# A change to a kernel

A Trainium2 kernel in Tile. Each change is traced through the code before it is run; then its result is given, and at the end why.

## The inputs

From the reference program:

~~~python
D_MODEL = 1024
BATCH = 1
SEQ = 1024
DEPTH = 1
CHUNK = 64
D_MIX = 2 * D_MODEL
SSD_WIDTH = D_MIX // 2
SSD_HEAD_DIM = 64
SSD_HEADS = SSD_WIDTH // SSD_HEAD_DIM
SSD_GROUPS = 2
SSD_STATE = 128
SSD_CONV = 4
SSD_XBC = SSD_WIDTH + 2 * SSD_GROUPS * SSD_STATE
ML_WIDTH = D_MIX - SSD_WIDTH
ML_HEADS = 8
ML_HEAD_DIM = ML_WIDTH // ML_HEADS
ML_CONV = 4
IN_COLS = (SSD_WIDTH + SSD_XBC + SSD_HEADS) + (4 * ML_WIDTH + 2 * ML_HEADS)
MOE_GROUPS = 4
EXPERTS_PER_GROUP = 8
N_EXPERTS = MOE_GROUPS * EXPERTS_PER_GROUP
TOP_K = 2
D_EXPERT = D_MODEL // 2
EPS = 1e-6
STAB_INIT = -1e30
HY_WIDTH = 512
HY_GROUPS = 8
HY_ORDER = 2
HY_EMB = 33
HY_BANDS = (HY_EMB - 1) // 2
HY_FILT_HIDDEN = 64
HY_FAST_DECAY = 0.3
HY_SLOW_DECAY = 1.5
HY_DECAY_TARGET = 1e-2
HY_MAX_DECAY = math.log(HY_DECAY_TARGET) / HY_FAST_DECAY
HY_MIN_DECAY = math.log(HY_DECAY_TARGET) / HY_SLOW_DECAY
HY_COLS = 3 * HY_WIDTH
RW_WIDTH = 512
RW_HEAD = 64
RW_HEADS = RW_WIDTH // RW_HEAD
RW_LORA_W = 64
def setup_inputs(seed=0):
    out = dict(first_inputs(seed))
    for name, value in second_inputs(seed + 1).items():
        if name != "x":
            out[name + "_2"] = value
    return out
def setup_inputs(seed=0):
    import zlib
    import numpy as np
    out = dict(_drawn_inputs(seed))
    spreads = {}
    factors = {'ssd_norm_w': 2.738,
     'ml_conv_b': 3.201,
     'ml_i_bias': 64.0,
     'ml_norm_w': 3.235,
     'router_g_b': 13.501,
     'router_e_b': 4.642,
     'rw_w2_2': 5.351,
     'rw_a0_2': 8.0,
     'rw_k_k_2': 25.177,
     'rw_k_a_2': 4.755,
     'rw_gn_w_2': 8.0,
     'rw_gn_b_2': 30.002,
     'ln1_b_2': 2.794,
     'ln2_b_2': 2.881,
     'norm2_w': 2.953,
     'hy_conv_b_2': 3.834,
     'hy_sin_freq_2': 3.174}
    for name, (base, spread) in spreads.items():
        noise = np.random.default_rng([zlib.crc32(name.encode()), seed]).standard_normal(out[name].shape)
        drawn = base * np.exp(spread * noise) if base else spread * noise
        out[name] = __import__('jax').numpy.asarray(drawn.astype(out[name].dtype))
    for name, factor in factors.items():
        out[name] = (out[name] * factor).astype(out[name].dtype)
    return out
~~~

## The kernel

This version passes the check below. Parts that the changes do not touch are left out, as marked.

~~~python
import math
from contextlib import ExitStack
import concourse.bass as bass
import concourse.tile as tile
from concourse import mybir
import concourse._compat as _compat
def _quiet(msg, *args, **kwargs):
    pass
_compat.warn_once_per_call_stack = _quiet
_compat.log.warn_once_per_call_stack = _quiet
try:
    bass.log.warn_once_per_call_stack = _quiet
# ... lines 13 to 21 left out
PSUM = bass.MemoryType.PSUM
DRAM = bass.MemoryType.DRAM
P = 128
D = 1024
L = 1024
# ... lines 27 to 36 left out
class Kern:
# ... lines 38 to 90 left out
    def split(self, h, l, raw, scale=None, eng=None):
# ... lines 92 to 106 left out
    def strassen(self, pg, fr, wr, p, load, operand, first, tok=False, nC=3, pool=()):
# ... lines 108 to 110 left out
        if tok:
            half = lambda x: x
# ... lines 113 to 115 left out
        else:
            half = lambda x: x.rearrange("p k (m c) -> p k m c", m=2)
# ... lines 118 to 169 left out
        for _ in range(3):
# ... lines 171 to 174 left out
    def rstd1(self, pool, var, eps, name, scale=1.0):
# ... lines 176 to 182 left out
        for _ in range(3):
# ... lines 184 to 194 left out
    def block1(self):
# ... lines 196 to 198 left out
        xs_d, z_d, v_d, o_d, y_d, yn_d = (dt_(n) for n in ("xs_d", "z_d", "v_d", "o_d", "y_d", "yn_d"))
# ... lines 200 to 211 left out
        with ExitStack() as cA:
            pst = cA.enter_context(tc.tile_pool(reuse_waits="tile", name="pst1", bufs=1, space=PSUM))
            pg = cA.enter_context(tc.tile_pool(reuse_waits="tile", name="pg", bufs=2, space=PSUM))
            with ExitStack() as cB:
                psm = cB.enter_context(tc.tile_pool(reuse_waits="tile", name="psm", bufs=1, space=PSUM))
                gm = self.ahead.enter_context(tc.tile_pool(reuse_waits="tile", name="gates2", bufs=1, side="right"))
                gt = gm.tile([P, GATES], F32, name="gates")
# ... lines 219 to 226 left out
                sp = cS.enter_context(tc.tile_pool(reuse_waits="tile", name="ssd", bufs=2, side="right"))
# ... lines 228 to 330 left out
    def in_1(self, w_in, xs_d, z_d, v_d, o_d, bc_d, q_d, k_d, g_d):
        nc, tc, I = self.nc, self.tc, self.I
        with ExitStack() as cB:
# ... lines 334 to 340 left out
            with tc.tile_pool(reuse_waits="tile", name="xload", bufs=1, side="right") as xp:
# ... lines 342 to 352 left out
                for g in ((0, 1), (2, 3), (4, 5, 6, 7)):
# ... lines 354 to 358 left out
                    for n, c in enumerate(g):
# ... lines 360 to 384 left out
            def products(c0, tok, first=False):
# ... lines 386 to 393 left out
                for blocks, Cs in self.strassen(pg, fr, wr, p, load, operand, first, tok, 4, (4, 5, 3)):
                    if later:
                        later.pop(0)()
                    yield blocks, Cs
            def tokmajor(c0, dst, gate=0, first=False):
                for _, Cs in products(c0, True, first):
                    pass
                for m, C in enumerate(Cs):
                    for j in range(2):
                        pending.append(lambda C=C[:, j], t0=j * 512 + m * 256, j=j: stored(C, j, dst[t0:t0 + 256], gate))
            def stored(C, j, dst, gate):
                if gate == 2:
                    nc.scalar.activation(C, C, AF.Tanh, scale=0.5)
                elif gate == 1:
                    th = us[:, j]
                    nc.scalar.activation(th, C, AF.Tanh, scale=0.5)
                    nc.vector.scalar_tensor_tensor(C, th, 1.0, C, op0=ALU.add, op1=ALU.mult)
                nc.scalar.dma_start(dst.rearrange("(t p) n -> p t n", p=P), C.rearrange("p (t n) -> p t n", t=2))
            tokmajor(0, z_d[:, :512], 1, True)
            us = xr.tile([P, 2, L], F32, name="u", tag="x12")
            with tc.tile_pool(reuse_waits="tile", name="conv", bufs=1, side="right") as tp:
                cw = tp.tile([P, 28, 4], F32, name="cw")
                cb = tp.tile([P, 28], F32, name="cb")
# ... lines 417 to 423 left out
                def conv_silu(x, ct):
                    u = us[:, ct % 2]
                    nc.scalar.activation(u, x, AF.Identity, bias=cb[:, ct:ct + 1], scale=cw[:, ct, 3:4])
                    for j in (1, 2, 3):
                        nc.vector.scalar_tensor_tensor(u[:, j:], x[:, :L - j], cw[:, ct, 3 - j:4 - j], u[:, j:],
                                                       op0=ALU.mult, op1=ALU.add)
                    nc.scalar.activation(x, u, AF.Tanh)
# ... lines 431 to 447 left out
                def chmajor(g):
                    for _, Cs in products(1024 + 512 * g if g < 3 else 2576 + 512 * (g - 3), False):
                        pass
                    for m, C in enumerate(Cs):
                        for i in range(2):
                            pending.append(lambda ct=g * 4 + m * 2 + i, x=C[:, i]: convolved(ct, x))
                tok = iter([(512, z_d[:, 512:], 1), (4624, v_d[:, :512]), (4624 + 512, v_d[:, 512:]),
                            (5648, o_d[:, :512], 2), (5648 + 512, o_d[:, 512:], 2)])
                def gates():
                    gt = p.tile([P, 2, L], F32, name="gt", tag="sC", bufs=4)
                    wg = us[:, 1, :256].rearrange("p (k c) -> p k c", c=32)
                    for o, c0 in ((0, 2560), (16, 6672)):
                        nc.sync.dma_start(wg[:, :, o:o + 16], w_in[:, c0:c0 + 16].rearrange("(k p) c -> p k c", p=P))
                    w = wr.tile([P, 2, 4, 256], F32R, name="sw")
                    wh, wl = (w[:, i, 0].rearrange("p (k c) -> p k c", c=32) for i in range(2))
                    self.split(wh, wl, wg)
                    graw = us[:32, 0]
                    for j, ops in enumerate((((1, 0), (2, 1)), ((5, 0), (1, 0), (3, 1)))):
                        ps = pg.tile([P, 512], F32, name="g", tag="g")
                        self.mm3(ps[:32], [(wh[:, i * 4 + k], wl[:, i * 4 + k], X[o][0][:, k], X[o][1][:, k])
                                           for o, i in ops for k in range(4)])
                        nc.scalar.copy(graw[:, j * 512:j * 512 + 512], ps[:32])
                    pt = psm.tile([P, NT, 32], F32, name="ptg", tag="s")
                    for c in range(NT):
                        nc.tensor.transpose(pt[:, c], graw[:, c * P:(c + 1) * P], self.ident[:32, :32])
                    flat = gt.rearrange("p a b -> p (a b)")
                    self.ssd_gates(self.carve(flat), self.carve(us[:, 1]), psm, pt)
                    nc.sync.dma_start(g_d, flat[:, :GATES])
                for g in range(7):
                    chmajor(g)
                    if g in (0, 1, 2, 4):
                        tokmajor(*next(tok))
                    if g == 5:
                        gates()
                tokmajor(*next(tok))
# ... lines 483 to 500 left out
        X = t2([NT, 24])
# ... lines 502 to 521 left out
        self.S = [None, None]
    def softplus(self, t, X, shape):
# ... lines 524 to 526 left out
        nc.scalar.activation(e, e, AF.Exp, scale=-1.0)
# ... lines 528 to 538 left out
        nc.vector.tensor_scalar(s, X, 0.0, None, op0=ALU.max)
        nc.vector.scalar_tensor_tensor(p, p, 2.0, s, op0=ALU.mult, op1=ALU.add)
        return p
    def ssd_chunk(self, sp, psm, c, bc_d, xs_d, z_d, y_d):
# ... lines 543 to 546 left out
        for g in range(2):
# ... lines 548 to 552 left out
            nc.sync.dma_start(z, z_d[tok, cs])
# ... lines 554 to 602 left out
            nc.scalar.activation(yf, yf, AF.Copy, scale=r)
            nc.sync.dma_start(y_d[tok, cs], yf)
    def mlstm_gates(self, gp, mgt, psm):
# ... lines 606 to 608 left out
        iT = t1([8, L], "iT")
        lT = t1([8, L], "lT")
# ... lines 611 to 639 left out
        for i, src in enumerate((a, inter, mt, wc)):
# ... lines 641 to 660 left out
    def mlstm_chunk(self, mp, psm, c, q_d, k_d, v_d, yn_d):
# ... lines 662 to 674 left out
        C = self.C
        Cn = mp.tile([P, 8, 129], F32, name="Cn") if c < NT - 1 else None
        for h0, n in ((0, 3), (3, 3), (6, 2)):
# ... lines 678 to 700 left out
            if Cn is not None:
# ... lines 702 to 705 left out
                for j in range(n):
                    nc.scalar.activation(kw[:, j], kt[:, j], AF.Copy, scale=self.mg[:, 3, c, h0 + j:h0 + j + 1])
# ... lines 708 to 731 left out
        for h in range(8):
            nc.scalar.activation(y[:, h], nd[:, h, :128], AF.Identity, bias=mb[:, h:h + 1], scale=den[:, h:h + 1])
# ... lines 734 to 746 left out
    def route(self, rq, rp, psm):
# ... lines 748 to 767 left out
        g = t1([P, 2, NT], "gate")
# ... lines 769 to 852 left out
    def expert(self, ep, psm, pst, pg, gi, gate, wg, wu, wd, next_raw):
        nc = self.nc
        X = ep.tile([P, D], F32, name="X")
        nc.gpsimd.memset(X, 0.0)
        nc.gpsimd.indirect_dma_start(out=X, out_offset=None, in_=self.h2_d,
                                     in_offset=bass.IndirectOffsetOnAxis(ap=gi, axis=0),
                                     bounds_check=L - 1, oob_is_err=False)
# ... lines 860 to 874 left out
        yield
        pgu = []
        for w in (wg, wu):
            ps = psm.tile([P, 512], F32, name="pgu", tag="s")
            for q in range(4):
                h, l = wload(w, q)
                for k in range(2):
                    for i, (a, b) in enumerate(((XTh, h), (XTh, l), (XTl, h))):
# ... lines 883 to 885 left out
            yield
        th = ep.tile([P, 512], F32, name="eth", bufs=1)
        nc.scalar.activation(th, pgu[0], AF.Tanh, scale=0.5)
# ... lines 889 to 896 left out
        yield
        py = pg.tile([P, D], F32, name="g", tag="g")
        for q in range(4):
            h, l = wload(wd, q, True)
            for half in range(2):
                sl = slice(half * 512, half * 512 + 512)
                for i, (a, b) in enumerate(((Hh, h), (Hh, l), (Hl, h))):
                    nc.tensor.matmul(py[:, sl], a[:, q], b[:, sl], start=q == 0 and i == 0, stop=q == 3 and i == 2)
        Y = ep.tile([P, D], F32, name="Y", bufs=1)
        nc.scalar.activation(Y, py, AF.Copy, scale=gate)
        nc.gpsimd.indirect_dma_start(out=self.x1_d, out_offset=bass.IndirectOffsetOnAxis(ap=gi, axis=0),
                                     in_=Y, in_offset=None, bounds_check=L - 1, oob_is_err=False,
                                     compute_op=ALU.add)
        yield
    def moe(self):
# ... lines 912 to 914 left out
        with ExitStack() as cD:
# ... lines 916 to 927 left out
            def next_raw(_):
# ... lines 929 to 939 left out
            def start(e):
                x = self.expert(ep, psm, pst, pg, self.idx[:, e:e + 1], self.gcol[:, e:e + 1],
                                *(w[e] for w in W), next_raw)
                next(x)
                return x
            for e in range(32):
                if e == 8:
                    ring, turn = own, 0
                    self.ahead.close()
                    cF = self.fill_pools = ExitStack()
# ... lines 950 to 953 left out
                if e >= 8:
                    next(fill, None)
# ... lines 956 to 958 left out
                next(now)
                if e:
                    next(last)
                next(now)
                if e:
                    next(last)
                last, now = now, ahead
            next(last)
            next(last)
            n = nc.values_load(self.nov[0:1, self.NOV:], min_val=0, max_val=self.NOV,
                               skip_runtime_bounds_check_because=why)
            with tc.If(n > 0):
                with tc.For_i(0, n, 1) as i:
# ... lines 972 to 995 left out
                    for _ in self.expert(ep, psm, pst, pg, ix, gc,
                                         *(w[bass.ds(e, 1)].rearrange("o k c -> (o k) c") for w in W), next_over):
                        pass
        self.dump("h2", self.h2_d)
    def combine(self, xh, xl):
        nc, tc, I = self.nc, self.tc, self.I
        with ExitStack() as c0:
# ... lines 1003 to 1026 left out
    def transpose_split(self, psm, x, xh, xl, c, tag="s"):
# ... lines 1028 to 1034 left out
    def hyena_filters(self, psm, p, w):
# ... lines 1036 to 1039 left out
        feats = w.tile([33, L], F32, name="feats", tag="hA", bufs=1)
        nc.sync.dma_start(feats, T["c_feats"])
        fw = [p.tile([n, 64], F32, name=f"fw{i}") for i, n in enumerate((33, 64, 64))]
# ... lines 1043 to 1057 left out
        for i in range(3):
            a = w.tile([64, L], F32, name="fa", tag="HR", bufs=1)
            n = w.tile([64, L], F32, name="fn", tag="HS", bufs=1)
            for half in range(2):
                sl = slice(half * 512, half * 512 + 512)
# ... lines 1063 to 1071 left out
            h = w.tile([64, L], F32, name="fh", tag="hA", bufs=1)
            nc.scalar.activation(h, a, AF.Sin)
            yield
# ... lines 1075 to 1078 left out
        for o in range(2):
            for half in range(2):
                ch = slice(half * 256, half * 256 + 256)
# ... lines 1082 to 1087 left out
                for b in range(8):
                    win = w.tile([P, 256], F32, name="win")
                    nc.scalar.activation(win, delt[:, ch], AF.Exp, scale=tcol[:, b:b + 1])
# ... lines 1091 to 1103 left out
                    if b % 2:
                        yield
                for kb in range(2):
                    HR = w.tile([P, 4, 256], F32, name="HR", bufs=1)
                    ab, ch_ = self.dft(psm, w, Fh, Fl, sp, kb, "C")
                    _, d = self.dft(psm, w, Fh, Fl, sp, kb, "S", (1,))
# ... lines 1110 to 1114 left out
                    yield
# ... lines 1116 to 1118 left out
                for kb in range(2):
                    HS = w.tile([P, 4, 256], F32, name="HS", bufs=1)
                    ef, gd = self.dft(psm, w, Fh, Fl, sp, kb, "S")
                    _, h_ = self.dft(psm, w, Fh, Fl, sp, kb, "C", (1,))
# ... lines 1123 to 1127 left out
                    yield
# ... lines 1129 to 1140 left out
    def dft(self, psm, w, Fh, Fl, z, kb, kind, rs=(0, 1)):
# ... lines 1142 to 1147 left out
        for up in (0, 2):
            ps = psm.tile([P, n, 256], F32, name="dps", tag="s")
            for i, r in enumerate(rs):
# ... lines 1151 to 1160 left out
    def block2(self, load_x2):
# ... lines 1162 to 1164 left out
        x1_t = dt_([2, P, 4, 512], "hx1_t")
        x2_T = dt_([512, L], "hx2_T")
        tg_d = dt_([2048, L], "tg_d")
        S = {n: dt_(sh, n) for n, sh in (
            ("X", [2, 16, P, 8, P]), ("SC", [2, 16, P, 4, 2 * P]),
            ("NA", [2, 64, 16, 8, 64]), ("H", [4, P, 32, 32]), ("HT", [4, P, 32, 32]),
            ("vt", [L, 512]), ("rkv", [4, 512, L]), ("bv", [512, L]), ("g", [512, L]),
            ("ytok", [2, L, 512]), ("yr", [512, L]))}
        rp = self.b2p = self.stack.enter_context(tc.tile_pool(reuse_waits="tile", name="b2", bufs=1))
        self.WS = rp.tile([64, 2, 8, 16], F32, name="WS")
        with ExitStack() as cA:
            hp = cA.enter_context(tc.tile_pool(reuse_waits="tile", name="x2T", bufs=1))
            xh = hp.tile([P, 8, L], F32R, name="x2h")
            xl = hp.tile([P, 8, L], F32R, name="x2l")
            load_x2(xh, xl)
            for _ in self.fill:
                pass
            self.fill_pools.close()
            wp = cA.enter_context(tc.tile_pool(reuse_waits="tile", name="w2", bufs=2))
            tp = cA.enter_context(tc.tile_pool(reuse_waits="tile", name="cv2", bufs=2))
            pg = cA.enter_context(tc.tile_pool(reuse_waits="tile", name="pg4", bufs=3, space=PSUM))
            w_in = I["w_in_2"][0]
            cT = ExitStack()
            pst = cT.enter_context(tc.tile_pool(reuse_waits="tile", name="pst", bufs=1, space=PSUM))
            cp_ = ExitStack()
            psm = cp_.enter_context(tc.tile_pool(reuse_waits="tile", name="psm4", bufs=2, space=PSUM))
            ri = cp_.enter_context(tc.tile_pool(reuse_waits="tile", name="rwi", bufs=1))
            rk = cp_.enter_context(tc.tile_pool(reuse_waits="tile", name="rwk", bufs=1))
# ... lines 1193 to 1201 left out
            def proj(c0):
                raw = wp.tile([P, 8, P], F32, name="raw2", bufs=2)
                nc.scalar.dma_start(raw, w_in[:, c0:c0 + P].rearrange("(k p) c -> p k c", p=P))
                wh = wp.tile([P, 8, P], F32R, name="wh2")
                wl = wp.tile([P, 8, P], F32R, name="wl2")
                self.split(wh, wl, raw)
                for sl in (slice(0, 512), slice(512, L)):
                    ps = pg.tile([P, 512], F32, name="g", tag="g")
                    self.mm3(ps, [(wh[:, k], wl[:, k], xh[:, k, sl], xl[:, k, sl]) for k in range(8)])
                    yield sl, ps
            def mix3(i):
                dst = tp.tile([P, L], F32, name="cv")
                ed = tp.tile([P, 1], F32, name="edge")
                add = nc.vector.scalar_tensor_tensor
                before, this, after = (ct[:, i, n:n + 1] for n in range(3))
                for sl, ps in proj(i * P if i < 12 else 1536 + (i - 12) * P):
                    a, b = sl.start, sl.stop
                    nc.scalar.activation(dst[:, sl], ps, AF.Identity, bias=ct[:, i, 3:4], scale=this)
# ... lines 1220 to 1227 left out
            self.rwkv_prep(rk, ri, tp, psm, pst, mix3, S)
            cp_.close()
            cTab = ExitStack()
            tab2 = cTab.enter_context(tc.tile_pool(reuse_waits="tile", name="tab2", bufs=1, side="right"))
            cTab1 = ExitStack()
            tab1 = cTab1.enter_context(tc.tile_pool(reuse_waits="tile", name="tab1", bufs=1, side="right"))
            for i in range(12):
                cv = mix3(i)
                if i >= 8:
                    nc.scalar.dma_start(x2_T[(i - 8) * P:(i - 7) * P], cv)
                    continue
                for mb in range(2):
                    pt = pst.tile([P, 4, P], F32, name="pt")
                    for r in range(4):
                        nc.tensor.transpose(pt[:, r], cv[:, mb * 512:mb * 512 + 512].rearrange(
                            "p (m r) -> p r m", r=4)[:, r], self.ident)
                    ev = tp.tile([P, 4, P], F32, name="cev", bufs=1)
                    nc.scalar.copy(ev, pt)
                    nc.scalar.dma_start((v_t if i < 4 else x1_t)[mb][:, :, (i % 4) * P:(i % 4 + 1) * P], ev)
            cT.close()
            c1 = ExitStack()
            psr = c1.enter_context(tc.tile_pool(reuse_waits="tile", name="psr", bufs=1, space=PSUM, side="right"))
            rc = c1.enter_context(tc.tile_pool(reuse_waits="tile", name="rwc", bufs=2, side="right"))
            FG = [pool.tile([P, 2, 4, 2, 256], F32, name=n + "f") for pool, n in ((tab1, "c_dft"), (tab2, "c_idft"))]
            for t, n in zip(FG, ("c_dft", "c_idft")):
                for b in range(2):
                    nc.sync.dma_start(t[:, b], self.const_in[n][:, b])
            self.SV, self.chain_y = [], []
            for d in range(2):
# ... lines 1257 to 1269 stand in the diff
            c2.callback(cTab1.close)
            cH = c2.enter_context(ExitStack())
            psm = cH.enter_context(tc.tile_pool(reuse_waits="tile", name="psh", bufs=3, space=PSUM))
            hyp = cH.enter_context(tc.tile_pool(reuse_waits="tile", name="hyp", bufs=2))
            hyw = cH.enter_context(tc.tile_pool(reuse_waits="tile", name="hyw", bufs=2))
            cN = c2.enter_context(ExitStack())
            psn = cN.enter_context(tc.tile_pool(reuse_waits="tile", name="psn", bufs=1, space=PSUM))
            yt = cN.enter_context(tc.tile_pool(reuse_waits="tile", name="ynt", bufs=1))
# ... lines 1278 to 1284 stand in the diff
                if c >= 10 and c % 2 == 0:
                    next(norm)
                    next(norm)
            c1.close()
            next(norm)
# ... lines 1290 to 1295 stand in the diff
            cH.close()
            cTab.close()
            self.block2_out(S["yr"], m_d, tg_d)
    def rwkv_prep(self, rk, ri, tp, psm, pst, mix3, S):
        nc, I = self.nc, self.I
        col = lambda name, ap, n=4: self._cols(rk, name, ap, n)
        w0 = rk.tile([P, 2, 4], F32, name="w0")
        a0 = rk.tile([P, 2, 4], F32, name="a0")
        w2 = rk.tile([P, 512], F32, name="rw2")
        a2 = rk.tile([P, 512], F32, name="ra2")
        for d in range(2):
# ... lines 1307 to 1330 left out
        for d, (at, ra, sk, rk_) in enumerate((((jm[up], ALU.is_gt), (jm[up], ALU.is_ge), (jm[dn], ALU.is_gt), (jm[dn], ALU.is_ge)),
# ... lines 1332 to 1343 left out
        tw = rk.tile([P, L], F32, name="tw")
        wa = rk.tile([P, L], F32, name="wa")
        nc.scalar.activation(tw, mix3(12 + 12), AF.Tanh)
        nc.gpsimd.tensor_copy(wa, mix3(12 + 13))
        gd = mix3(12 + 14)
        nc.scalar.activation(gd, gd, AF.Tanh, scale=0.5)
        nc.vector.tensor_scalar(gd, gd, 0.5, 0.5, op0=ALU.mult, op1=ALU.add)
        for j in range(4):
            for half in range(2):
                sl = slice(half * 512, half * 512 + 512)
                ps = psm.tile([P, 512], F32, name="gps", tag="s")
                nc.tensor.matmul(ps, g2[:, j * P:(j + 1) * P], gd[:, sl], start=True, stop=True)
                ev = tp.tile([P, 512], F32, name="cev", bufs=1)
# ... lines 1357 to 1361 left out
        def normalised(k, j):
            kk = rk.tile([P, L], F32, name="kkn")
            nc.vector.tensor_scalar(kk, k, kkw[:, j:j + 1], None, op0=ALU.mult)
            pn = pst.tile([P, 8, 2], F32, name="pn", tag="pt")
            for half in range(2):
                sq = tp.tile([P, 512], F32, name="sq", tag="cev", bufs=1)
                nc.scalar.activation(sq, kk[:, half * 512:half * 512 + 512], AF.Square)
                for t in range(4):
                    nc.tensor.matmul(pn[:, half * 4 + t], sq[:, t * P:(t + 1) * P], sel, start=True, stop=True)
# ... lines 1371 to 1373 left out
            for half in range(2):
                sl = slice(half * 512, half * 512 + 512)
                pr = pst.tile([2, 4, P], F32, name="pr", tag="pt")
                for t in range(4):
                    nc.tensor.transpose(pr[:, t], rs[:, half * 4 + t], self.ident)
                rr_ = tp.tile([2, 512], F32, name="rsr", tag="cev", bufs=1)
# ... lines 1380 to 1384 left out
        def inputs(j):
            js = slice(j * P, (j + 1) * P)
            for i in (1, 0, 2):
                cv = mix3(12 + 4 * i + j)
                nc.scalar.dma_start(S["rkv"][i, js], cv)
                if i == 1:
                    normalised(cv, j)
            for q in range(2):
                pt = pst.tile([P, 4, P], F32, name="pt", tag="pt")
                for t in range(4):
                    nc.tensor.transpose(pt[:, t], cv[:, (q * 4 + t) * P:(q * 4 + t + 1) * P], self.ident)
                ev = tp.tile([P, 4, P], F32, name="cev", bufs=1)
                nc.scalar.copy(ev, pt)
                nc.scalar.dma_start(S["vt"][q * 512:q * 512 + 512, js].rearrange("(t p) n -> p t n", p=P), ev)
        def unit(j, hf, d):
# ... lines 1400 to 1405 left out
            if d == 0:
                self._rows = [rk.tile([P, 512], F32, name=n, bufs=2) for n in ("rr", "rkk", "rv", "kk", "kds")]
                for t, i in zip((3, 1, 0, 2), (3, 1, 0, 2)):
# ... lines 1409 to 1414 left out
            nc.scalar.activation(E, ps, AF.Tanh, bias=w0[:, d, j:j + 1], scale=0.5)
# ... lines 1416 to 1418 left out
            nc.scalar.activation(A, ps, AF.Tanh, bias=a0[:, d, j:j + 1], scale=0.5)
# ... lines 1420 to 1426 left out
            nc.scalar.activation(cw, cw, AF.Exp, scale=-1.0)
# ... lines 1428 to 1456 left out
            yield
            for q in range(2):
                SC = rk.tile([P, 4, 6, 64], F32, name="SC", bufs=2)
                qs = slice(hf * 8 + q * 4, hf * 8 + q * 4 + 4)
                for h in range(2):
# ... lines 1462 to 1466 left out
                    nc.vector.tensor_tensor(SC[:, :, 1:6:4] if h else SC[:, :, 0:4:3], ps,
# ... lines 1468 to 1471 left out
                nc.scalar.copy(SC[:, :, 2:5:2], pt.rearrange("p c (h n) -> p c h n", h=2))
                nc.sync.dma_start(S["SC"][d, qs, :, j].rearrange("c p n -> p c n"),
                                  SC[:, :, 2:].rearrange("p c a n -> p c (a n)"))
                nc.sync.dma_start(S["NA"][d, :, qs, j * 2:j * 2 + 2].rearrange("i c h t -> i c (h t)"),
                                  SC[0:64, :, :2].rearrange("i c h t -> i c (h t)"))
                for h in range(2):
                    nc.sync.dma_start(S["X"][d, qs, 64:, j * 2 + h, :64].rearrange("c i t -> i c t"),
                                      SC[64:128, :, h])
# ... lines 1480 to 1485 left out
            yield
        before, invs = None, [self.rwkv_inv(ri, psm, j, S) for j in range(4)]
        for n in range(16):
# ... lines 1489 to 1492 left out
            next(u)
            if before:
                next(before)
            before = u
            for lag in (4, 7, 8):
                if n >= lag and (n - lag) % 4 == 0:
                    next(invs[(n - lag) // 4])
        next(before)
        for inv in invs:
            for _ in inv:
                pass
# ... lines 1504 to 1516 left out
    def rwkv_inv(self, rk, psm, j, S):
# ... lines 1518 to 1541 left out
        yield
        ri, ro = slice(0, 32), slice(32, 64)
        for d in range(2):
# ... lines 1545 to 1565 left out
            yield
    def rwkv_step(self, rc, psr, step, S):
        nc = self.nc
        lo, hi = slice(0, 64), slice(64, 128)
        cc = (step, 15 - step)
        T = []
        for d, c in enumerate(cc):
            SA = rc.tile([P, 8, P], F32, name="cSA", bufs=4)
            nc.sync.dma_start(SA, S["X"][d, c])
            UV = rc.tile([P, 8, 64], F32, name="cUV", bufs=3)
            UV_src = S["vt"][c * 64:c * 64 + 64].rearrange("p (h n) -> p h n", h=8)
            nc.sync.dma_start(UV[hi], UV_src)
            SC = rc.tile([P, 8, P], F32, name="cSC", bufs=4)
            nc.sync.dma_start(SC, S["SC"][d, c].rearrange("p j (h n) -> p (j h) n", h=2))
            nc.sync.dma_start(self.SV[d][hi], UV_src)
            T.append((SA, SC, UV, self.SV[d]))
        X = []
        for SA, SC, UV, SV in T:
            xp = psr.tile([P, 8, 64], F32, name="cxp", tag="x", bufs=2)
            for h in range(8):
# ... lines 1586 to 1592 stand in the diff
                nc.tensor.matmul(up[:, h], SA[hi, h, 64:], x[hi, h], start=True, stop=True)
            nc.scalar.copy(UV[lo], up)
        for d, (SA, SC, UV, SV) in enumerate(T):
            if step < 15:
                sp = psr.tile([64, 8, 64], F32, name="csp", tag="s", bufs=1)
                for h in range(8):
                    nc.tensor.matmul(sp[:, h], SC[:, h, :64], UV[:, h], start=True, stop=True)
                SVn = rc.tile([P, 8, 64], F32, name=f"cSV{d}", bufs=3)
                nc.vector.tensor_tensor(SVn[lo], sp, SV[lo], op=ALU.add)
# ... lines 1602 to 1614 stand in the diff
                nc.tensor.matmul(yp[:, h], SC[:, h, 64:], UV[:, h], start=False, stop=True)
# ... lines 1616 to 1622 stand in the diff
            zt = hyp.tile([P, 8, 256], F32, name="zt")
# ... lines 1624 to 1633 stand in the diff
        Q = nc.gpsimd.tensor_tensor
        ch = slice(half * 256, half * 256 + 256)
        def dft(kb, cs):
            ks = slice(kb * P, (kb + 1) * P)
            pss = []
            for up in (0, 2):
                ps = psm.tile([P, 2, 256], F32, name="dps", tag="h")
                for r in range(2):
                    for mb in range(2):
                        nc.tensor.matmul(ps[:, r], F[:, mb, r + up, cs, ks], zt[:, mb * 4 + r + up],
                                         start=mb == 0, stop=mb == 1)
                pss.append(ps)
            t = [hyw.tile([P, 2, 256], F32, name=f"dev{i}", bufs=1) for i in range(2)]
            for i in range(2):
                nc.scalar.copy(t[i], pss[i])
            a = hyw.tile([P, 2, 256], F32, name=f"da{cs}", bufs=1)
            b = hyw.tile([P, 2, 256], F32, name=f"db{cs}", bufs=1)
# ... lines 1651 to 1656 stand in the diff
            nc.scalar.dma_start(HR, self.hr_d[o, kb][:, :, ch])
            HS = hyw.tile([P, 4, 256], F32, name="hHS")
            nc.scalar.dma_start(HS, self.hs_d[o, kb][:, :, ch])
            ab, ch_ = dft(kb, 0)
            yield
            ef, gd = dft(kb, 1)
            ZR = hyw.tile([P, 4, 256], F32, name="ZR")
            ZS = hyw.tile([P, 4, 256], F32, name="ZS")
            V(ZR[:, 0], ab[:, 0], ab[:, 1], op=ALU.add)
            Q(ZR[:, 1], ab[:, 0], ab[:, 1], op=ALU.subtract)
            V(ZR[:, 2], ch_[:, 0], gd[:, 1], op=ALU.add)
# ... lines 1668 to 1672 left out
            PR = hyw.tile([P, 4, 256], F32, name="PR", bufs=1)
            PS = hyw.tile([P, 4, 256], F32, name="PS", bufs=1)
# ... lines 1675 to 1684 left out
                Q(d2[:, :, 1], s2[:, :, 0], s2[:, :, 1], op=ALU.subtract)
            A, B, Cc, Dd = (ZR[:, i] for i in range(4))
            E_, F_, G_, H_ = (ZS[:, i] for i in range(4))
            U = UV[:, kb]
            V(U[:, 0], A, Cc, op=ALU.add)
            Q(U[:, 2], A, Cc, op=ALU.subtract)
            V(U[:, 1], B, G_, op=ALU.add)
            Q(U[:, 3], B, G_, op=ALU.subtract)
            V(U[:, 4], F_, H_, op=ALU.subtract)
            Q(U[:, 6], F_, H_, op=ALU.add)
            V(U[:, 5], E_, Dd, op=ALU.add)
# ... lines 1696 to 1702 stand in the diff
                nc.scalar.dma_start(x1, x1_t[mb][:, :, ch])
                for r2 in range(2):
                    ps = psm.tile([P, 2, 256], F32, name="ips", tag="h")
                    for i in range(2):
                        r = r2 * 2 + i
                        for n, (kb, cs) in enumerate(((0, 0), (0, 1), (1, 0), (1, 1))):
                            nc.tensor.matmul(ps[:, i], G[:, kb, r, cs, ms], UV[:, kb, cs * 4 + r],
                                             start=n == 0, stop=n == 3)
                    V(zt[:, mb * 4 + r2 * 2:mb * 4 + r2 * 2 + 2], x1[:, r2 * 2:r2 * 2 + 2], ps, op=ALU.mult)
                    yield
        else:
            for t in range(2):
                cht = half * 2 + t
                x2 = hyw.tile([P, 256, 4], F32, name="hx2", tag="hx")
                nc.scalar.dma_start(x2, x2_T[cht * P:(cht + 1) * P].rearrange("p (m r) -> p m r", r=4))
                cs_ = slice(t * P, t * P + P)
                for r2 in range(2):
                    ps = psm.tile([P, 2, 256], F32, name="ips", tag="h")
                    for i in range(2):
                        r = r2 * 2 + i
                        for n, (kb, cs) in enumerate(((0, 0), (0, 1), (1, 0), (1, 1))):
                            nc.tensor.matmul(ps[:, i], UV[:, kb, cs * 4 + r, cs_], G[:, kb, r, cs],
                                             start=n == 0, stop=n == 3)
                    xv = x2[:, :, r2 * 2:r2 * 2 + 2].rearrange("p m r -> p r m")
                    V(xv, xv, ps, op=ALU.mult)
                    yield
                x2f = x2.rearrange("p m r -> p (m r)")
# ... lines 1730 to 1736 stand in the diff
        for q in range(2):
            nc.vector.bn_stats(bs[:, q], x[:, q * 512:q * 512 + 512])
        mv = p.tile([P, 2], F32, name=name + "mv")
        nc.vector.bn_aggr(mv, bs)
        r = self.rstd1(p, mv[:, 1:2], eps, name + "r")
        nc.vector.scalar_tensor_tensor(x, x, mv[:, 0:1], w, op0=ALU.subtract, op1=ALU.mult)
        if pool:
            nc.scalar.activation(x, x, AF.Copy, scale=r)
            nc.gpsimd.tensor_tensor(x, x, b, op=ALU.add)
        else:
            nc.vector.scalar_tensor_tensor(x, x, r, b, op0=ALU.mult, op1=ALU.add)
    def rwkv_norm(self, psn, p, S):
# ... lines 1749 to 1751 left out
        yield
        for t in (3, 4, 2, 5, 1, 6, 0, 7):
# ... lines 1754 to 1772 left out
            for h in range(8):
                nc.scalar.activation(y3[:, h], y3[:, h], AF.Identity, bias=nb[:, h:h + 1], scale=r[:, h:h + 1])
# ... lines 1775 to 1778 left out
            for j in range(4):
                nc.scalar.activation(yt[:, j], pt[:, j], AF.Identity, bias=gnb[:, j:j + 1], scale=gnw[:, j:j + 1])
# ... lines 1781 to 1785 left out
            yield
    def gated_projection(self, p, psm, w, ah, al, g_d, c):
# ... lines 1788 to 1793 left out
        for hf in range(2):
# ... lines 1795 to 1800 left out
            yield sl, tg
    def rwkv_out(self, yr_d, tg_d):
        nc, tc = self.nc, self.tc
        m_d = self.dp.tile([D, L], F32, name="m_d")
        with ExitStack() as c0:
            psm = c0.enter_context(tc.tile_pool(reuse_waits="tile", name="psm5", bufs=2, space=PSUM, side="right"))
            p = c0.enter_context(tc.tile_pool(reuse_waits="tile", name="out1", bufs=2, side="right"))
            yh = p.tile([P, 4, L], F32R, name="yrh", bufs=1)
            yl = p.tile([P, 4, L], F32R, name="yrl", bufs=1)
            for j in range(4):
                y = p.tile([P, L], F32, name="yr", bufs=1)
                nc.sync.dma_start(y, yr_d[j * P:(j + 1) * P])
                self.split(yh[:, j], yl[:, j], y)
            for c in range(8):
                for sl, t in self.gated_projection(p, psm, self.I["w_hy_out_2"][0], yh, yl, tg_d, c):
                    nc.sync.dma_start(m_d[c * P:(c + 1) * P, sl], t)
        return m_d
    def block2_out(self, z_d, m_d, tg_d):
        nc, tc, I = self.nc, self.tc, self.I
        x3_d = self.dp.tile([L, D], F32, name="x3_d")
        with ExitStack() as c0:
            cM = c0.enter_context(ExitStack())
            mxp = cM.enter_context(tc.tile_pool(reuse_waits="tile", name="mixT", bufs=1))
            mh, ml = zip(*([mxp.tile([P, 8, 512], F32R, name=f"m{n}{i}") for n in "hl"] for i in range(2)))
            cW = c0.enter_context(ExitStack())
            wop = cW.enter_context(tc.tile_pool(reuse_waits="tile", name="wo3", bufs=1, side="right"))
            with ExitStack() as c3:
                psm = c3.enter_context(tc.tile_pool(reuse_waits="tile", name="psm6", bufs=4, space=PSUM))
                p = c3.enter_context(tc.tile_pool(reuse_waits="tile", name="out2", bufs=2))
                zh = p.tile([P, 4, L], F32R, name="zh", bufs=1)
                zl = p.tile([P, 4, L], F32R, name="zl", bufs=1)
                for cc in range(4):
                    zr = p.tile([P, L], F32, name="zr")
                    nc.scalar.dma_start(zr, z_d[cc * P:(cc + 1) * P])
                    self.split(zh[:, cc], zl[:, cc], zr)
                for c in range(8):
                    for sl, t in self.gated_projection(p, psm, I["w_rw_out_2"][0], zh, zl, tg_d[1024:], c):
# ... lines 1838 to 1852 left out
            cF = c0.enter_context(ExitStack())
# ... lines 1854 to 1858 left out
            with ExitStack() as c3:
# ... lines 1860 to 1864 left out
                for c in range(NT):
# ... lines 1866 to 1869 left out
                    for hf in range(2):
                        sl = slice(hf * 512, hf * 512 + 512)
                        ps = pg.tile([P, 512], F32, name="wps", tag="g")
                        self.mm3(ps, [(mh[j][:, k, cj], ml[j][:, k, cj], wh[:, sl], wl[:, sl])
                                      for k, (wh, wl) in enumerate(wos)])
# ... lines 1875 to 1882 left out
                    if c == 3:
                        xh = mxp.tile([P, 8, 512], F32R, name="xh", tag="mh0")
                        xl = mxp.tile([P, 8, 512], F32R, name="xl", tag="ml0")
                        for i, x in enumerate((B11, B21)):
# ... lines 1887 to 1895 left out
            cW.close()
            h_d = self.ffn_hidden(cF, pg, mxp, xr, fr, X, {7: T3, 5: B12, 6: B11, 4: B21, 3: B22})
            cF.close()
            cM.close()
            self.ffn_down(pg, h_d, x3_d)
    def ffn_hidden(self, cF, pg, mxp, xr, fr, X, raw_x):
        nc, tc, I = self.nc, self.tc, self.I
        h_d = self.dp.tile([FF, L], F32, name="h_d")
# ... lines 1904 to 1916 left out
        for f in range(FF // 256):
            fs = slice(f * 256, f * 256 + 256)
            def load(pool):
                raw = pool.tile([P, 8, 512], F32, name="sraw")
                for i, n in enumerate(("gate", "up")):
# ... lines 1922 to 1924 left out
            for blocks, Cs in self.strassen(pg, fr, wr, p, load, operand, f == 0):
                for i, j in blocks:
                    g, u = (C[:, i, j * 512:j * 512 + 512] for C in Cs)
                    th = p.tile([P, 512], F32, name="fth")
                    nc.scalar.activation(th, g, AF.Tanh, scale=0.5)
# ... lines 1930 to 1933 left out
    def ffn_down(self, pg, h_d, x3_d):
# ... lines 1935 to 1937 left out
        S = 3
        with ExitStack() as c0:
# ... lines 1940 to 1943 left out
            r2 = c0.enter_context(tc.tile_pool(reuse_waits="tile", name="draw2", bufs=1))
            rp = lambda nm: r1 if nm in ("A00", "B00", "A10", "B10") else r2
            acc = {i: ap.tile([P, 4, 512], F32, name=f"acc{i}") for i in range(1, 8)}
            z = lambda dt=F32R: zp.tile([P, S, 512], dt, name="z")
            for n in range(3):
# ... lines 1949 to 1957 left out
                for op in (1, 2, 7, 5, 6, 4, 3):
                    if op == 7:
                        S2, T2 = (r2.tile([P, S, 512], F32, name=nm) for nm in ("S2", "T2"))
# ... lines 1961 to 2005 left out
            l2w = r2.tile([P, D], F32, name="l2w")
            nc.sync.dma_start(l2w, row_bcast(I["ln2_w_2"][0], D))
            l2b = r2.tile([P, D], F32, name="l2b")
            nc.sync.dma_start(l2b, row_bcast(I["ln2_b_2"][0], D))
            for t in range(4):
# ... lines 2011 to 2021 left out
                for i, cc in enumerate(((a[2], a[6]), (a[4], a[7]))):
                    c = i * 4 + t
                    x = zp.tile([P, D], F32, name="z") if t == 3 else p.tile([P, D], F32, name="dx", bufs=3)
                    for j in range(2):
                        sl = slice(j * 512, j * 512 + 512)
                        ps = pg.tile([P, 512], F32, name="g", tag="g")
                        self.mm3(ps, [(ah[:, i, t * P:t * P + P], al[:, i, t * P:t * P + P], bh[:, j], bl[:, j])
                                      for (ah, al), (bh, bl) in zip(A, B)])
# ... lines 2030 to 2032 left out
def shape_constants():
# ... lines 2034 to 2038 left out
    cs = np.stack([np.cos(ang), np.sin(ang)], axis=2)
# ... lines 2040 to 2052 left out
def kernel(**inputs):
    import numpy as np
    import concourse.bacc as bacc
    from concourse.bass_utils import run_bass_kernel_spmd
# ... lines 2057 to 2062 left out
    out = nc.dram_tensor("out", (1, L, D), F32, kind="ExternalOutput").ap()
# ... lines 2064 to 2067 left out
~~~

## The check

Each version is built for the chip and then run in the instruction-level simulator with its race detector on. The run must end, and the outputs must be finite and agree with the reference within bounds. A version can fail by a data race, a semaphore race, a deadlock, NaN or inf, wrong values, a read of memory that it has not written, or a refusal by the build. The simulator fills memory that was never written with NaN and refuses most reads of bytes that still belong to an earlier tile. Tile gives a tile its slot at its first write; tiles of one tag take their slots in the order in which the code first writes them, while other ready work may be reordered; a deadlock over slots is found when the kernel is built. The race detector takes semaphore waits and drains, with what follows from them, as order. Queue order serves between TensorE's matmuls and transposes, except in the row-tile case below; on another engine it does not order a compute instruction's write after an earlier compute instruction's read, whatever the distance. It also counts as data races, when nothing orders them, two engines on one PSUM bank and 32-partition quadrant, reads included; two matmuls from different row tiles of one tiling mode into one bank and quadrant; and two Pool instructions in which different Q7 cores both read or both write the same 16 partitions, the cores being counted from each operand's start partition. A wait on an engine's compute instruction covers its earlier compute instructions. Most reads of SBUF or PSUM bytes last written under another tensor's name are refused, padding included.

## Change 1, to the kernel above

~~~diff
--- before.py
+++ after.py
@@ -1257,13 +1257,26 @@
                 sv = rc.tile([P, 8, 64], F32, name=f"cSV{d}", bufs=3)
                 nc.vector.memset(sv[0:64], 0.0)
                 self.SV.append(sv)
-            for i in range(16):
-                t = tp.tile([P, L], F32, name="tgt", tag="cv")
-                for sl, ps in proj(3456 + i * P):
-                    nc.scalar.activation(t[:, sl], ps, AF.Tanh, scale=0.5)
-                nc.scalar.dma_start(tg_d[i * P:(i + 1) * P], t)
-                if i in (4, 6, 8, 10, 12, 14):
-                    self.rwkv_step(rc, psr, (4, 6, 8, 10, 12, 14).index(i), S)
+            def gates(n):
+                for i in range(n):
+                    t = tp.tile([P, L], F32, name="tgt", tag="cv")
+                    for sl, ps in proj(3456 + i * P):
+                        nc.scalar.activation(t[:, sl], ps, AF.Tanh, scale=0.5)
+                        if sl.stop == L:
+                            nc.scalar.dma_start(tg_d[i * P:(i + 1) * P], t)
+                        yield
+            gate = gates(16)
+            for _ in range(2 * 8):
+                next(gate)
+            order = self.stack.enter_context(ExitStack())
+            order.enter_context(tc.manual_schedule(engines={mybir.EngineType.PE}))
+            STEPS = (2,2,2,2,2,2,2,2,)
+            for c, n in enumerate(STEPS):
+                self.rwkv_step(rc, psr, c, S)
+                for _ in range(n):
+                    next(gate)
+            for _ in gate:
+                pass
         z_d = dt_([512, L], "hz_d")
         with ExitStack() as c2:
             c2.callback(cTab.close)
@@ -1278,7 +1291,7 @@
             norm = self.rwkv_norm(psn, yt, S)
             next(norm)
             mixer = self.hyena_mixer(FG, psm, hyp, hyw, v_t, x1_t, x2_T, z_d)
-            for c, n in zip(range(6, 16), [2, 2, 2, 2, 2, 2, 3, 3, 3, 3]):
+            for c, n in zip(range(len(STEPS), 16), (2,2,2,2,2,2,4,4,)):
                 self.rwkv_step(rc, psr, c, S)
                 for _ in range(n):
                     next(mixer)
@@ -1290,6 +1303,7 @@
             next(norm)
             for _ in mixer:
                 pass
+            order.close()
             cTab1.close()
             m_d = self.rwkv_out(z_d, tg_d)
             cN.close()
@@ -1586,7 +1600,8 @@
                 nc.tensor.matmul(xp[hi, h], SA[:, h, :64], SV[:, h], start=True, stop=True)
             X.append(rc.tile([P, 8, 64], F32, name="cX", bufs=3))
             nc.scalar.activation(X[-1][hi], xp[hi], AF.Copy, scale=-1.0)
-        self.chain_out(rc, psr, S)
+        ys = self.chain_y
+        self.chain_out(rc, psr, S, ys[:1])
         for (SA, SC, UV, SV), x in zip(T, X):
             up = psr.tile([64, 8, 64], F32, name="cup", tag="x", bufs=2)
             for h in range(8):
@@ -1602,13 +1617,15 @@
                 nc.vector.tensor_tensor(SVn[lo], SVn[lo], self.WS[:, d, :, cc[d]:cc[d] + 1].to_broadcast([64, 8, 64]),
                                         op=ALU.mult)
                 self.SV[d] = SVn
+            if d == 0:
+                self.chain_out(rc, psr, S, ys[1:])
         self.chain_y = [(d, cc[d], *t, X[d]) for d, t in enumerate(T)]
         if step == 15:
-            self.chain_out(rc, psr, S)
-    def chain_out(self, rc, psr, S):
+            self.chain_out(rc, psr, S, self.chain_y)
+    def chain_out(self, rc, psr, S, ys):
         nc = self.nc
         lo = slice(0, 64)
-        for d, c, SA, SC, UV, SV, X in self.chain_y:
+        for d, c, SA, SC, UV, SV, X in ys:
             yp = psr.tile([64, 8, 64], F32, name="cyp", tag="y", bufs=1)
             for h in range(8):
                 nc.tensor.matmul(yp[:, h], SA[lo, h, 64:P], SV[lo, h], start=True, stop=False)
@@ -1616,7 +1633,6 @@
             Y = X[lo].rearrange("p h n -> p (h n)")
             nc.scalar.copy(Y, yp.rearrange("p h n -> p (h n)"))
             nc.scalar.dma_start(S["ytok"][d, c * 64:c * 64 + 64], Y)
-        self.chain_y = []
     def hyena_mixer(self, FG, psm, hyp, hyw, v_t, x1_t, x2_T, z_d):
         zs = []
         for half in range(2):
@@ -1624,10 +1640,12 @@
             for b in range(2):
                 self.nc.scalar.dma_start(zt[:, b * 4:b * 4 + 4], v_t[b][:, :, half * 256:half * 256 + 256])
             zs.append(zt)
-        for o in range(2):
-            for half in range(2):
-                zs[half] = yield from self.hyena(o, half, zs[half], psm, hyp, hyw, FG, x1_t, x2_T, z_d)
-    def hyena(self, o, half, zt, psm, hyp, hyw, FG, x1_t, x2_T, z_d):
+        a, b = ([self.hyena(o, half, zs, psm, hyp, hyw, FG, x1_t, x2_T, z_d) for half in range(2)] for o in range(2))
+        for gen in (a[0], a[1], a[0], b[0], a[1], b[1], b[0], b[1]):
+            for _ in range(4):
+                next(gen)
+                yield
+    def hyena(self, o, half, zs, psm, hyp, hyw, FG, x1_t, x2_T, z_d):
         nc = self.nc
         F, G = FG
         V = nc.vector.tensor_tensor
@@ -1651,6 +1669,7 @@
             V(a, t[0], t[1], op=ALU.add)
             Q(b, t[0], t[1], op=ALU.subtract)
             return a, b
+        zt = zs[half]
         UV = hyp.tile([P, 2, 8, 256], F32, name="UV")
         for kb in range(2):
             HR = hyw.tile([P, 4, 256], F32, name="hHR", bufs=1)
@@ -1696,7 +1715,7 @@
             Q(U[:, 7], E_, Dd, op=ALU.subtract)
             yield
         if o == 0:
-            zt = hyp.tile([P, 8, 256], F32, name="zt")
+            zt = zs[half] = hyp.tile([P, 8, 256], F32, name="zt")
             for mb in range(2):
                 ms = slice(mb * P, mb * P + P)
                 x1 = hyw.tile([P, 4, 256], F32, name="hx")
@@ -1730,7 +1749,7 @@
                 if "z_hy" in self.dbg:
                     nc.scalar.dma_start(self.dbg["z_hy"][cht * P:(cht + 1) * P], x2f)
                 nc.scalar.dma_start(z_d[cht * P:(cht + 1) * P], x2f)
-        return zt
+        yield
     def layer_norm_rows(self, p, x, w, b, name, eps=1e-5, pool=False):
         nc = self.nc
         bs = p.tile([P, 2, 6], F32, name=name + "bs")
~~~

### Trace

1. The diff, hunk by hunk.
 - Hunk 1: the gate loop becomes the generator `gates(16)`, yielding after each half. Sixteen `next` calls run first, then PE is put under `tc.manual_schedule`, then chain steps 0 to 7 run with two `next` each. Touches `tg_d`, tag `cv`, pool `pg` and `psr` tags x, s, y.
 - Hunk 2: chain steps 8 to 15 are paired with mixer counts (2,2,2,2,2,2,4,4).
 - Hunk 3: `order.close()` after the mixer is drained.
 - Hunks 4 to 6: `chain_out` takes a list. Entry 0 runs before the `cup` products, entry 1 after the d = 0 state update. `self.chain_y = []` is removed.
 - Hunk 7: the mixer interleaves four `hyena` generators, four `next` calls a turn.
 - Hunks 8 to 10: `zt` is read from and written back to `zs[half]`; `return zt` becomes `yield`.

2. Gate count. Each `i` gives two yields, so 16 tiles give 32. The first loop takes `2 * 8` = 16 (i = 0 to 7), and eight steps of 2 take 16 more (i = 8 to 15). The DMA to `tg_d` stands under `if sl.stop == L` before the yield, so the 32nd `next` has already issued the store of rows 1920 to 2047. `for _ in gate: pass` then ends the generator. All 2048 rows are written.

3. Step numbering. `enumerate(STEPS)` gives 0 to 7, `range(len(STEPS), 16)` gives 8 to 15, and the count tuple has eight entries, so `zip` cuts nothing. Step 0 finds `self.chain_y = []`, so both slices are empty. At step 15, `ys` still names step 14's list; entry 1 is emitted under `if d == 0`, outside `if step < 15`. Then `self.chain_out(rc, psr, S, self.chain_y)` emits step 15's two. Each chunk is stored once per direction, and the removed clear is harmless because `chain_y` is replaced each step.

4. Does the fixed PE order close a cycle over slots? PE order in step c is xp0, xp1, yp(c-1,0), up0, up1, sp0, yp(c-1,1), sp1.
 - `cX`, bufs=3: X(c,1) needs X(c-1,0), released after the copy and the `ytok` DMA of yp(c-1,0). That product does not need X(c,1), and up1, which does need xp1's slot, comes later. X(c,0) needs X(c-2,1), finished in step c-1.
 - `cUV`, bufs=3: UV(c,1) needs UV(c-1,0), last read by yp(c-1,0). xp1 reads `SV[:, h]`, whose high half comes from a later sync DMA, but only PE is held to code order and that DMA is ready on its own.
 - `cSA` and `cSC`, bufs=4: step c+1 holds both steps' pairs, and step c+2 starts after entry 1 is emitted.
 - `cSV0`/`cSV1`, bufs=3: the tile for step c+3 is allocated in step c+2, after step c's last read in step c+1.
 - Tags s and y, one slot each: sp1 waits for the vector add of sp0, and yp(c-1,1) waits for the copy of yp(c-1,0); both precede them. No cycle appears.

5. PSUM space. `pg` has 3 banks and `psr` 2 + 1 + 1 = 4, making 7 while `pst` is closed. Later `psh` 3 + `psn` 1 + `psr` 4 = 8. The eight banks suffice.

6. Mixer slots. The turns are a0, a1, a0, b0, a1, b1, b0, b1. `UV` has two slots: a0 and a1 take them, b0's third one needs a0 finished, which the third turn provides, and b1's needs a1, which the fifth provides. `zt` has two: a0's new tile needs `zs[0]`, whose reads all come in a0's first turn. `zt = zs[half]` runs at a generator's first `next`, so b0 picks up the tile filled by a0's second turn. The data flow between a and b agrees, provided eight `next` calls finish each generator's work.

7. Do eight calls finish it? In the forward loop, each kb yields after `dft(kb, 0)` and again after `Q(U[:, 7], ...)`: four yields. For o == 0 the inverse yields in `mb` by `r2`: four more, each right after the `V(zt[...])` write, so the eighth call completes `zt`. That closes a0 and a1.

8. The same count for o == 1. Call 5: t=0, r2=0. Call 6: t=0, r2=1. Call 7 resumes past the inner loop, runs `x2f = ...` and `nc.scalar.dma_start(z_d[cht * P:(cht + 1) * P], x2f)` for t=0, then stops in t=1, r2=0. Call 8 runs `V(xv, xv, ps, op=ALU.mult)` for t=1, r2=1 and stops at its `yield`. The store for t=1 stands after that yield and needs call 9, which would stop at the new trailing `yield`. Does anything make call 9? b0 appears in the turn list twice, as does b1: 2 × 4 = 8 each. `for _ in mixer: pass` only exhausts the outer generator, which ends after its 32nd yield; it does not drain the inner ones. Previously `yield from` ran every `hyena` to its end. An unseen extra yield could only move the stop earlier.

9. Consequence. For half 0 the missing `cht` is 1 and for half 1 it is 3, so rows 128 to 255 and 384 to 511 of `z_d` have no writer: the only printed store to it is that one. `order.close()` is followed by `self.rwkv_out(z_d, tg_d)`, where `nc.sync.dma_start(y, yr_d[j * P:(j + 1) * P])` runs for j = 0 to 3. At j = 1 and j = 3 it reads DRAM rows that nothing wrote; the bytes are NaN fill, and `self.split` and the products would carry them into `m_d`.

10. Forecast. The gate, chain and slot changes hold in the printed lines. The lost tail of b0 and b1 occurs on every schedule, since it is fixed in Python at trace time. The first failure met should be the read of half of `z_d` unwritten; NaN in the output would be only its later effect.

Verdict before the run: it reads memory that it has not written, or goes out of bounds (chance of passing: 4 in 100).

### Result

The version produced NaN or inf.

~~~text
NonfiniteError: hz_d_23723 has 131072 nan elements, 100%
~~~

## Trying a fix

Steps 8 and 9 found this fault. The message's 131072 elements are one 128 by 1024 block of `hz_d`, and 100% is that whole block, as read for j = 1 or 3. A repair must put each store before the yield that ends the eighth call.

~~~diff
--- before.py
+++ after.py
@@ -1745,10 +1745,11 @@
                     xv = x2[:, :, r2 * 2:r2 * 2 + 2].rearrange("p m r -> p r m")
                     V(xv, xv, ps, op=ALU.mult)
-                    yield
+                    if r2 == 0:
+                        yield
                 x2f = x2.rearrange("p m r -> p (m r)")
                 if "z_hy" in self.dbg:
                     nc.scalar.dma_start(self.dbg["z_hy"][cht * P:(cht + 1) * P], x2f)
                 nc.scalar.dma_start(z_d[cht * P:(cht + 1) * P], x2f)
-        yield
+                yield
     def layer_norm_rows(self, p, x, w, b, name, eps=1e-5, pool=False):
         nc = self.nc
~~~

For `o == 1` each `t` now yields after `r2 == 0` and after its store, so four forward and four inverse yields still make eight, and the eighth call has issued both stores. For `o == 0` the eighth yield stays in place. The order of PE instructions and the slot order are unchanged, and each `hx` tile gets its last use before the next generator's turn. What remains is a fault in later code that the NaN read hid, which weighs little. Chance of passing: 88 in 100.

The patched version passed the check.

The run confirms the repair in build and simulator; the patched version was not run on a chip. It cures the fault and gives up nothing of the change: the turns, the counts and the PE order stay. The first try's "A repair must put each store before the yield" is too strong: a ninth `next` on each generator in `b` after the turns would issue the last store too, with the trailing `yield` kept.

## Why change 1 failed

The check's rule decides the case: memory never written is filled with NaN. Before the change, `yield from` in `hyena_mixer` resumed each `hyena` to its end, so the code after the last `yield` always ran, and the place of that `yield` did not matter.

The code settles that a chip is harmed: no instruction writes those rows, so stale DRAM bytes would enter the result (not run).

The trace in hindsight. The forecast found the right fault, but the verdict named a read of unwritten memory where the result is NaN or inf. Steps 8 and 9 hold and decided the cause. Step 10 missed only the kind of failure: it put NaN down as a later effect, while the run reported the unwritten rows by their NaN fill.

The run likely stopped before step 9's spread into `m_d`. Step 4's argument for `xp1` rests on the SV load not waiting behind the UV load printed before it on the same queue. The patched version keeps those lines and passes, which settles that doubt, along with the PE order and the slots of steps 4 to 6, in the build and simulator.

To carry over. When a generator run to its end by `yield from` is instead resumed a fixed number of times, count its yields and check that no instruction the result needs, such as a store, stands after the last one reached. Draining the outer generator does not finish inner ones driven by `next`.
